# A change to a kernel

A Trainium2 kernel in raw Bass. Each change is traced through the code before it is run; then its result is given, and at the end why.

## The inputs

From the reference program:

~~~python
D_MODEL = 1024
BATCH = 1
SEQ = 2048
DEPTH = 1
D_MIX = D_MODEL
D_CONV = D_MIX // 2
D_REC = D_MIX - D_CONV
CONV_WIDTH = 31
REC_EXPAND = 128
REC_HEADS = D_REC // REC_EXPAND
REC_DK = REC_EXPAND
REC_DV = D_REC // REC_HEADS
CHUNK = 64
D_IN = 2 * D_CONV + 4 * D_REC
IN_SPLITS = (D_CONV, 2 * D_CONV, 2 * D_CONV + D_REC, 2 * D_CONV + 2 * D_REC, 2 * D_CONV + 3 * D_REC)
N_GROUPS = 4
EXPERTS_PER_GROUP = 8
N_EXPERTS = N_GROUPS * EXPERTS_PER_GROUP
TOP_K = 2
D_EXPERT = D_MODEL // 4
EXPERT_BLOCK = 128
EPS = 1e-6
kernel_name = "hybrid_conv_hgrn2_hmoe_adaln"
_drawn_inputs = setup_inputs
def setup_inputs(seed: int = 0) -> dict:
    key = jax.random.key(seed)
    ks = jax.random.split(key, 24)
    nrm = jax.random.normal
    f32 = jnp.float32
    L, D = DEPTH, D_MODEL
    return {
        "x": nrm(ks[0], (BATCH, SEQ, D), f32),
        "c": nrm(ks[1], (BATCH, D), f32),
        "w_ada": nrm(ks[2], (L, D, 6 * D), f32) * (0.5 * D ** -0.5),
        "b_ada": nrm(ks[3], (L, 6 * D), f32) * 0.01,
        "g_pre_mix": 1.0 + 0.01 * nrm(ks[4], (L, D), f32),
        "g_post_mix": 1.0 + 0.01 * nrm(ks[5], (L, D), f32),
        "w_in": nrm(ks[6], (L, D, D_IN), f32) * D ** -0.5,
        "dw_kernel": nrm(ks[7], (L, CONV_WIDTH, D_CONV), f32) * CONV_WIDTH ** -0.5,
        "dw_bias": nrm(ks[8], (L, D_CONV), f32) * 0.01,
        "conv_ln_gain": 1.0 + 0.01 * nrm(ks[9], (L, D_CONV), f32),
        "conv_ln_bias": nrm(ks[10], (L, D_CONV), f32) * 0.01,
        "lb_logits": nrm(ks[11], (L + 1, D_REC), f32) * 0.1,
        "rec_norm_gain": 1.0 + 0.01 * nrm(ks[12], (L, REC_DV), f32),
        "w_out": nrm(ks[13], (L, D_MIX, D), f32) * D_MIX ** -0.5,
        "g_pre_ffn": 1.0 + 0.01 * nrm(ks[14], (L, D), f32),
        "g_post_ffn": 1.0 + 0.01 * nrm(ks[15], (L, D), f32),
        "w_router_group": nrm(ks[16], (L, D, N_GROUPS), f32) * D ** -0.5,
        "b_router_group": nrm(ks[17], (L, N_GROUPS), f32) * 0.01,
        "w_router_expert": nrm(ks[18], (L, D, N_EXPERTS), f32) * D ** -0.5,
        "b_router_expert": nrm(ks[19], (L, N_EXPERTS), f32) * 0.01,
        "w_gate": nrm(ks[20], (L, N_EXPERTS, D, D_EXPERT), f32) * D ** -0.5,
        "w_up": nrm(ks[21], (L, N_EXPERTS, D, D_EXPERT), f32) * D ** -0.5,
        "w_down": nrm(ks[22], (L, N_EXPERTS, D_EXPERT, D), f32) * D_EXPERT ** -0.5,
    }
def setup_inputs(seed=0):
    import zlib
    import numpy as np
    out = dict(_drawn_inputs(seed))
    spreads = {}
    factors = {'g_post_mix': 3.306,
     'dw_bias': 2.996,
     'conv_ln_gain': 3.862,
     'conv_ln_bias': 3.623,
     'lb_logits': 3.434,
     'rec_norm_gain': 3.389,
     'g_post_ffn': 8.0,
     'b_router_expert': 2.958}
    for name, (base, spread) in spreads.items():
        noise = np.random.default_rng([zlib.crc32(name.encode()), seed]).standard_normal(out[name].shape)
        drawn = base * np.exp(spread * noise) if base else spread * noise
        out[name] = __import__('jax').numpy.asarray(drawn.astype(out[name].dtype))
    for name, factor in factors.items():
        out[name] = (out[name] * factor).astype(out[name].dtype)
    return out
~~~

## The kernel

This version passes the check below. Parts that the changes do not touch are left out, as marked.

~~~python
import concourse.bass as bass
from concourse import mybir
from contextlib import ExitStack
F32 = mybir.dt.float32
F32R = mybir.dt.float32r
I32 = mybir.dt.int32
U32 = mybir.dt.uint32
BF16 = mybir.dt.bfloat16
ALU = mybir.AluOpType
ACT = mybir.ActivationFunctionType
AX = mybir.AxisListType
P = 128
D = 1024
KD = D // P
SEQ = 2048
DC = 512
NCH = DC // P
NH = 4
CW = 31
HALO = CW - 1
T = 512
NB = SEQ // T
NT = T // P
CH = 64
NTILES = SEQ // P
NG, NEG = 4, 8
NE = NG * NEG
# ... lines 28 to 30 left out
NBLK = 64
MINBLK = 2 * SEQ // P
WSLOTS = 3
TAB = NBLK + 2
# ... lines 35 to 46 left out
def wait_apart(eng, sem, value, passed):
    eng.wait_ge(sem, value)
    eng.sem_inc(passed, 1)
class Chain:
    def __init__(self, eng, sem, base=0):
        self.eng, self.sem, self.base, self.n = eng, sem, base, 0
    def step(self, ins):
        ins.then_inc(self.sem, 1)
        self.n += 1
# ... lines 56 to 60 left out
def mixer_phase(nc, ap, c):
    with ExitStack() as ctx:
        sb = lambda n, s, d=F32: ctx.enter_context(nc.sbuf_tensor(n, s, d))
        def sem(n):
            c.mixer_sems.append(ctx.enter_context(nc.semaphore(n)))
            return c.mixer_sems[-1]
        col = lambda n, k: c.cols[:, VEC[n][0] + k:VEC[n][0] + k + 1]
        def overlaid(name, shape):
            with nc.sbuf_tensor(name, shape, F32) as values:
# ... lines 70 to 114 left out
        mod_step, diag_ready, row_done, bias_ready = (
            sem(n) for n in ("mod_step", "diag_ready", "row_done", "bias_ready"))
# ... lines 117 to 129 left out
        y_cleared = sem("y_cleared")
        pool_passed, dve_passed, sp_passed = c.pool_passed, sem("dve_passed"), c.sp_passed
# ... lines 132 to 138 left out
        oT_psum, yT_rec, yT_conv = sem("oT_psum"), sem("yT_rec"), sem("yT_conv")
# ... lines 140 to 146 stand in the diff
        NPIECE = 12
        GATE, Q, FG, VI, GG = DC, 2 * DC, 3 * DC, 4 * DC, 5 * DC
        PIECES = [((j * P, P), (GATE + j * P, P)) for j in range(NCH)]
# ... lines 150 to 159 left out
        diag = [yt[:, 1, 0:512], yt[:, 1, 512:D]]
# ... lines 161 to 212 left out
        def _(sp):
# ... lines 214 to 241 left out
            sp.wait_ge(proj_ready, NB * AU)
            load_ada(sp, 10)
            sp.wait_ge(ada_summed, 8)
            load_ada(sp, 11)
        @block.gpsimd
# ... lines 247 to 252 stand in the diff
                else:
# ... lines 254 to 258 left out
                for w in ws:
                    g = tile_no(t, w)
                    rows = slice(g * P, (g + 1) * P)
                    pool.wait_ge(x1_ready, g + 1)
# ... lines 263 to 270 stand in the diff
                        load_residual(t, w + 2)
            ch = Chain(pool, mask_step)
            ch.step(nc.gpsimd.memset(c.ident[:], 0.0))
            ch.step(nc.gpsimd.memset(c.ones[:], 1.0))
# ... lines 275 to 278 left out
            ch.step(nc.gpsimd.affine_select(out=c.ident[:], in_=c.ident[:], compare_op=ALU.not_equal, fill=1.0,
                                            base=0, pattern=[[-1, P]], channel_multiplier=1))
            ch.step(nc.gpsimd.affine_select(out=c.causal[:], in_=c.causal[:], compare_op=ALU.is_ge, fill=0.0,
                                            base=0, pattern=[[1, P]], channel_multiplier=-1))
            ch.sync()
# ... lines 284 to 289 stand in the diff
                           allow_slow_non_contiguous=True).then_inc(route_in, 16)
            pool.dma_start(c.wroute[:, :, NG:NR],
                           ap["w_router_expert"][0].rearrange("(k p) n -> p k n", p=P)).then_inc(route_in, 16)
            pool.dma_start(c.brow[0:1, 0:NG], ap["b_router_group"]).then_inc(route_in, 16)
            pool.dma_start(c.brow[0:1, NG:NR], ap["b_router_expert"]).then_inc(route_in, 16)
# ... lines 295 to 304 left out
            pool.wait_ge(ada_summed, 7)
# ... lines 306 to 313 stand in the diff
# ... lines 314 to 734 left out
        def _(dve):
# ... lines 736 to 739 left out
            def ada_sums(m, halves=(0, 1)):
                if m in (2, 5):
                    dve.wait_ge(proj_ready, AU if m == 2 else NB * AU)
                for half in halves:
                    p = 2 * m + half
                    dve.wait_ge(*ada_load(p))
                    for k in range(4):
# ... lines 747 to 749 left out
                        else:
                            mod_chain.sync()
                            ins = V.scalar_tensor_tensor(out=ada_acc[m], in0=w, scalar=factor, in1=ada_acc[m],
# ... lines 753 to 764 left out
            def rest_of_input(t, i):
                dve.wait_ge(hT_split, t * NT + i + 1)
                tok = slice(i * P, (i + 1) * P)
                V.tensor_tensor(hT_rest[:, :, tok], hT[:, :, tok], hT_high[:, :, tok].bitcast(F32),
                                ALU.subtract).then_inc(hT_ready, 1)
# ... lines 770 to 772 left out
            def conv(t):
# ... lines 774 to 778 left out
                def taps(pair, w0, w1):
                    for w in range(w0, w1):
                        for j in pair:
# ... lines 782 to 787 left out
                            else:
                                dve.wait_ge(conv_step, done[j])
                                ins = V.scalar_tensor_tensor(out=cv[:, j], in0=u[:, j, w:w + T], scalar=tap, in1=cv[:, j],
# ... lines 791 to 1021 left out
            for t in range(NB):
                conv(t)
                if t == 0:
                    dve.wait_ge(ada_cols_done, 3)
                    mod_chain.link(V.tensor_tensor(m_of(3), pT[:, 3 * KD:4 * KD], b_ada_of(3), ALU.add))
                    dve.sem_inc(mod_ready, 1)
                steps(t)
            steps(NB)
def routing_phase(nc, ap, c):
# ... lines 1031 to 1222 stand in the diff
            for i in (0, 2):
                last = V.tensor_scalar(col[:, i:i + 1], col[:, i:i + 1], float(NE - 1), None, ALU.min)
# ... lines 1225 to 1228 left out
            L(V.scalar_tensor_tensor(out=col[:, 2:3], in0=third[:], scalar=float(-NE * WSLOTS), in1=col[:, 2:3], op0=ALU.mult, op1=ALU.add))
            at = 0
            for i, n in enumerate((NE, NE, TAB)):
# ... lines 1232 to 1245 stand in the diff
    eng.dma_start(c.wgu[:, s, :, FE:2 * FE], w("w_up")).then_inc(c.gu_in[s], 16)
def load_down(eng, ap, c, e, s):
    eng.dma_start(c.wd[:, s], ap["w_down"][0][bass.ds(e, 1)].rearrange("a (k p) n -> p (a k) n", p=P)).then_inc(c.wd_in[s], 16)
def expert_phase(nc, ap, c):
    with ExitStack() as ctx:
        sb = lambda n, s, d=F32: ctx.enter_context(nc.sbuf_tensor(n, s, d))
        sem = lambda n: ctx.enter_context(nc.semaphore(n))
        psum = lambda n: ctx.enter_context(nc.psum_tensor(n, [P, 512], F32))
        QK = 2
        NQ = KD // QK
        xg = c.xg
        x_high = sb("x_high", [P, KD, P], F32R)
        with nc.sbuf_tensor("x_raw", [P, KD, P], F32) as x_raw:
            pass
        x_rest = sb("x_rest", [P, KD, P], F32R)
        w_high, w_rest = sb("w_high", [P, KD, 2 * FE], F32R), sb("w_rest", [P, KD, 2 * FE], F32R)
# ... lines 1262 to 1277 stand in the diff
        quarter_done, silu_ready, hh_ready = sem("quarter_done"), sem("silu_ready"), sem("hh_ready")
        h_turned, hT_ready, y_ready, y_saved = sem("h_turned"), sem("hT_e"), sem("y_e"), sem("y_saved")
        y_stored = [sem("y_stored0"), sem("y_stored1")]
        pool_passed, sp_passed = c.pool_passed, c.sp_passed
# ... lines 1282 to 1284 left out
        def rank_of(eng, b):
            both = eng.value_load(c.block_rank[0:1, bass.ds(b, 1)], min_val=0, max_val=NE * WSLOTS - 1)
            return both % NE, both // NE
        @block.sync
        def _(sp):
            expert_at = lambda r: sp.value_load(c.rank_expert[0:1, bass.ds(r, 1)], min_val=0, max_val=NE - 1)
            end_of = lambda r: sp.value_load(c.rank_end[0:1, bass.ds(r, 1)], min_val=0, max_val=NBLK)
            def announce(loaded, landed, n):
                sp.wait_ge(landed, n)
                sp.sem_inc(loaded, 1)
            def next_gate_up(r, s):
                e = expert_at(r + WSLOTS)
                wait_apart(sp, w_rest_ready, 4 * end_of(r) + 1, sp_passed)
                load_gate_up(sp, ap, c, e, s)
            def next_down(r, s):
# ... lines 1300 to 1308 stand in the diff
                announce(down_loaded, c.wd_in[s], 16 * turn)
# ... lines 1310 to 1323 left out
            ROUNDS = NTILES // 2
            gate_up_landed(0, 0, 1)
# ... lines 1326 to 1345 stand in the diff
                pool.indirect_dma_start(c.row_weight[:, s:s + 1], None, ap["weight"], bass.IndirectOffsetOnAxis(assigned[:, s:s + 1], 0),
                                        bounds_check=2 * SEQ - 1, oob_is_err=False).then_inc(weight_in[s], 16)
            def store(b, s, before):
                nc.gpsimd.tensor_copy(places[:, s:s + 1], c.block_place[:, bass.ds(b, 1)]).then_inc(place_copied, 1)
                pool.wait_ge(place_copied, b + 1)
                wait_apart(pool, y_saved, 2 * b + 3, pool_passed)
                if before is not None:
# ... lines 1353 to 1360 stand in the diff
            pool.wait_ge(c.weight_stored, 16)
# ... lines 1362 to 1364 left out
            for s in range(2):
                wait_apart(pool, x_turned, 2 * s + 6, pool_passed)
# ... lines 1367 to 1383 left out
        def _(pe):
# ... lines 1385 to 1413 left out
            def turn_hidden(b):
                pe.wait_ge(hh_ready, b + 1)
# ... lines 1416 to 1425 stand in the diff
# ... lines 1426 to 1440 left out
        def _(act):
# ... lines 1442 to 1447 left out
            def empty_turned(b):
                act.wait_ge(x_turned, 2 * b + 1)
                if not (isinstance(b, int) and b == 0):
                    act.wait_ge(quarter_done, 4 * b - 2)
                for k in range(4):
                    last = A(x_raw[:, k, :], pt[0][:, k * P:(k + 1) * P], ACT.Identity, scale=c.scale2[:, k:k + 1], bias=c.shift2[:, k:k + 1])
                last.then_inc(x_raw_act, 1)
            def round_input(b, half):
                act.wait_ge((x_raw_act, x_raw_dve)[half], b + 1)
                A(x_high[:, 4 * half:4 * half + 4, :], x_raw[:, 4 * half:4 * half + 4, :], ACT.Copy).then_inc(x_high_ready, 1)
# ... lines 1458 to 1462 left out
            def save(b, s, half, times):
# ... lines 1464 to 1467 left out
# ... lines 1468 to 1479 stand in the diff
            round_weights(1, slot, 1)
            empty_turned(1)
            round_input(1, 0)
# ... lines 1483 to 1507 left out
        def _(dve):
            V = nc.vector
            def rest_of_weights(b, slot, q):
                dve.wait_ge(w_high_ready, 4 * b + q + 1)
                part = slice(QK * q, QK * q + QK)
                V.tensor_tensor(w_rest[:, part, :], c.wgu[:, bass.ds(slot, 1), part, :].rearrange("p a k n -> p (a k) n"),
                                w_high[:, part, :].bitcast(F32), ALU.subtract).then_inc(w_rest_ready, 1)
            def empty_turned(b):
                dve.wait_ge(x_turned, 2 * b + 2)
                if not (isinstance(b, int) and b == 0):
                    dve.wait_ge(quarter_done, 4 * b)
                for j in range(4):
                    k = 4 + j
                    last = V.tensor_scalar(x_raw[:, k, :], pt[1][:, j * P:(j + 1) * P], c.scale2[:, k:k + 1], c.shift2[:, k:k + 1], ALU.mult, ALU.add)
                last.then_inc(x_raw_dve, 1)
            def rest_of_input(b, half):
                dve.wait_ge(x_high_ready, 2 * b + half + 1)
                part = slice(4 * half, 4 * half + 4)
                V.tensor_tensor(x_rest[:, part, :], x_raw[:, part, :], x_high[:, part, :].bitcast(F32), ALU.subtract).then_inc(x_rest_ready, 1)
# ... lines 1527 to 1529 left out
            def save_hidden(b):
# ... lines 1531 to 1548 stand in the diff
            empty_turned(1)
            gated(0, 0)
            rest_of_input(1, 0)
# ... lines 1552 to 1573 left out
        sb = lambda n, s, d=F32: ctx.enter_context(nc.sbuf_tensor(n, s, d))
        sem = c.sem
        RING = 8
# ... lines 1577 to 1624 left out
def build(nc, ap, out):
    c = Kept()
    c.mixer_sems = []
    with ExitStack() as ctx:
        sb = lambda n, s, d=F32: ctx.enter_context(nc.sbuf_tensor(n, s, d))
        c.ident, c.ones, c.causal = (sb(n, [P, P]) for n in ("ident", "ones", "causal"))
        c.cols = sb("cols", [P, NVEC])
# ... lines 1632 to 1637 stand in the diff
        ap["xn"] = nc.dram_tensor("xn_dram", (SEQ, D), F32, kind=DEBUG_KIND).ap()
        ap["y"] = nc.dram_tensor("y_dram", (SEQ + P, D), F32, kind="Internal").ap()
        ap["weight"] = nc.dram_tensor("weight_dram", (2 * SEQ, 1), F32, kind="Internal").ap()
# ... lines 1641 to 1652 left out
        c.x1_all, c.grow2 = sb("x1_all", [P, NTILES, D]), sb("grow2", [P, D])
        c.sem = lambda n: ctx.enter_context(nc.semaphore(n))
        c.x1_in = c.sem("x1_in")
        with ExitStack() as moe:
            eb = lambda n, s, d=F32: moe.enter_context(nc.sbuf_tensor(n, s, d))
            c.block_token, c.block_assign = eb("block_token", [P, TAB], I32), eb("block_assign", [P, TAB], I32)
# ... lines 1659 to 1665 stand in the diff
# ... lines 1666 to 1670 left out
DEBUG_KIND = "Internal"
# ... lines 1672 to 1685 left out
~~~

## The check

Each version is built for the chip and then run in the instruction-level simulator with its race detector on. The run must end, and the outputs must be finite and agree with the reference within bounds. A version can fail by a data race, a semaphore race, a deadlock, NaN or inf, wrong values, a read of memory that it has not written, or a refusal by the build. The simulator fills memory that was never written with NaN and refuses most reads of bytes that still belong to an earlier tile.

## Change 1, to the kernel above

~~~diff
--- before.py
+++ after.py
@@ -140,7 +140,7 @@
         a_norm, a_out, a_ln = (sem(n) for n in ("a_norm", "a_out", "a_ln"))
         conv_step, q_gated, ke_ready, y_normed, diff_ready = (
             sem(n) for n in ("conv_step", "q_gated", "ke_ready", "y_normed", "diff_ready"))
-        CONV_STEPS, MASK_STEPS = NCH * CW + 2 * NCH, 10
+        CONV_STEPS, MASK_STEPS = NCH * CW + 2 * NCH, 11
         block = ctx.enter_context(nc.Block())
         x_d, x1_d, xn_d = ap["x"][0], ap["x1"], ap["xn"]
         w_d = ap["w_in"][0].rearrange("(k p) n -> p k n", p=P)
@@ -247,6 +247,9 @@
         def _(pool):
             def load_residual(t, w):
                 pool.dma_start(xres[:, w % 2], x_d[tile_no(t, w) * P:tile_no(t, w) * P + P, :]).then_inc(res_in[w % 2], 16)
+            def clear_y(g):
+                pool.dma_start(ap["y"][g * P:(g + 1) * P, :].rearrange("p (a n) -> p a n", n=64),
+                               c.zeros[:].unsqueeze(1).to_broadcast([P, D // 64, 64])).then_inc(y_cleared, 16)
             def store(t, ws):
                 if t < NB:
                     pool.wait_ge(proj_ready, (t + 1) * AU)
@@ -263,8 +266,10 @@
                     pool.dma_start(x1_d[rows, :], yt[:, w % 2]).then_inc(x1_stored[w % 2], 16)
                     pool.wait_ge(xn_ready, g + 1)
                     pool.dma_start(xn_d[rows, :], xres[:, w % 2]).then_inc(xn_stored[w % 2], 16)
-                    pool.dma_start(ap["y"][rows, :].rearrange("p (a n) -> p a n", n=64),
-                                   c.zeros[:].unsqueeze(1).to_broadcast([P, D // 64, 64])).then_inc(y_cleared, 16)
+                    if t < NB:
+                        clear_y(g)
+                        if t == NB - 1 and w < 3:
+                            clear_y(NTILES - 2 + w)
                     if w + 2 in ws:
                         pool.wait_ge(rT_ready, 2 * g + 2)
                         pool.wait_ge(xn_stored[w % 2], t * 32 + 16 * (w // 2))
@@ -284,6 +289,7 @@
             ch.step(nc.gpsimd.memset(c.causal[0:CH, CH:P], 0.0))
             ch.step(nc.gpsimd.memset(c.restart[:].rearrange("p (n k) -> p n k", k=CH)[:, :, 0:1], 0.0))
             ch.step(nc.gpsimd.memset(c.zeros[:], 0.0))
+            ch.step(nc.gpsimd.iota(c.first8[:], [[1, NEG]], base=0, channel_multiplier=0, allow_small_or_imprecise_dtypes=True))
             ch.sync()
             assert ch.n == MASK_STEPS
             pool.dma_start(c.wroute[:, :, 0:NG], ap["w_router_group"][0].rearrange("(k p) n -> p k n", p=P),
@@ -306,8 +312,6 @@
             pool.dma_start(wo[:], ap["w_out"][0].rearrange("(k p) n -> p k n", p=P)).then_inc(wo_in, 16)
             for t in range(NB + 1):
                 store(t, [w for w in range(NT) if present("y", (w,), t)])
-            pool.dma_start(ap["y"][SEQ:SEQ + P, :].rearrange("p (a n) -> p a n", n=64),
-                           c.zeros[:].unsqueeze(1).to_broadcast([P, D // 64, 64])).then_inc(y_cleared, 16)
             for s in x1_stored + xn_stored:
                 pool.wait_ge(s, NB * 32)
             pool.wait_ge(y_cleared, (NTILES + 1) * 16)
@@ -1031,192 +1035,196 @@
     with ExitStack() as ctx:
         sb = lambda n, s, d=F32: ctx.enter_context(nc.sbuf_tensor(n, s, d))
         sem = lambda n: ctx.enter_context(nc.semaphore(n))
+        psum = lambda n: ctx.enter_context(nc.psum_tensor(n, [P, 512], F32))
         BIG = 1e30
         NA = 2 * NTILES
-        lane, blk = sb("lane", [P, P]), sb("blk", [P, TAB])
-        assign, blkrow = sb("assign", [P, NA]), sb("blkrow", [P, 16])
+        GROUP = 8
+        lane, blk, turn_of = sb("lane", [P, P], BF16), sb("blk", [P, TAB], BF16), sb("turn_of", [P, NA], BF16)
         here, after, beyond = sb("here", [P, 1]), sb("after", [P, 1]), sb("beyond", [P, 1])
         weight, weight_turned = sb("weight", [P, 2, NTILES]), sb("weight_turned", [NA, P])
-        tri, one16 = sb("tri16", [P, P], BF16), sb("one16", [P, P], BF16)
-        trif = sb("trif", [P, P])
-        t16 = [sb(f"t16_{i}", [P, NTILES]) for i in range(12)]
+        behind, one16 = sb("behind16", [P, P], BF16), sb("one16", [P, P], BF16)
+        behindf, restart = sb("behindf", [P, P]), sb("expert_start", [P, NE, NTILES], BF16)
+        t16 = [sb(f"t16_{i}", [P, NTILES]) for i in range(10)]
         g4 = [sb(f"g4_{i}", [P, NTILES, NG]) for i in range(3)]
-        e8 = [sb(f"e8_{i}", [P, NTILES, NEG]) for i in range(6)]
-        big = [sb(f"big{i}", [P, NTILES, NE]) for i in range(4)]
-        hot = sb("hot", [P, NTILES, NE], BF16)
-        cum = sb("cum", [P, NTILES + 1, NE], BF16)
-        x32 = [sb(f"x32_{i}", [P, NE]) for i in range(4)]
-        cmp_ = sb("cmp", [P, TAB, NE])
-        destf, rowi, blki = sb("destf", [P, NA]), sb("rowi", [P, NA], I32), sb("blki", [P, NA], I32)
-        rowf, blkf = sb("rowf", [P, NA]), sb("blkf", [P, NA])
-        RING = 8
-        at_row, at_blk = sb("at_row", [P, RING, P]), sb("at_blk", [P, RING, TAB])
-        dest = sb("dest", [P, 2, NTILES], I32)
+        e8 = [sb(f"e8_{i}", [P, NTILES, NEG]) for i in range(7)]
+        by_group = sb("by_group", [P, NTILES, NE])
+        picked, ranked = sb("picked", [P, 2, NE, NTILES]), sb("ranked", [P, NE, NTILES])
+        hot, cum = sb("hot", [P, NE, NTILES], BF16), sb("cum", [P, NE, NTILES], BF16)
+        padded_int, padded, ends, starts = sb("padded_int", [P, NE], I32), sb("padded", [P, NE]), sb("ends", [P, NE]), sb("starts", [P, NE])
+        destf, dest = sb("destf", [P, NA]), sb("dest", [P, NA], I32)
+        parts_int, parts = sb("parts_int", [P, 2, NA], I32), sb("parts", [P, 2, NA], BF16)
+        at_row, at_blk = sb("at_row", [P, NA, P], BF16), sb("at_blk", [P, NA, 2, TAB], BF16)
+        assign = sb("assign", [P, TAB])
+        counted, block_end, spare = sb("counted", [P, NE]), sb("block_end", [P, NE]), sb("spare", [P, 1])
         listed, rank, upto = sb("listed", [P, NE]), sb("rank", [P, NE]), [sb(f"upto{i}", [P, NE]) for i in range(3)]
         col, total, third = sb("col", [P, 3]), sb("total", [P, 1], I32), sb("third", [P, 1], I32)
         spread = sb("spread", [P, 2 * NE + TAB])
-        pr = ctx.enter_context(nc.psum_tensor("prank", [P, 512], F32))
-        pc = ctx.enter_context(nc.psum_tensor("pcount", [P, 512], F32))
-        pi = ctx.enter_context(nc.psum_tensor("pindex", [P, 512], F32))
-        pw = ctx.enter_context(nc.psum_tensor("pweight", [P, 512], F32))
-        pk = ctx.enter_context(nc.psum_tensor("pranks", [P, 512], F32))
-        iota_done, tri_done, dve_step = sem("iota_done"), sem("tri_done"), sem("route_step")
+        diag = sb("gain_diag", [P, KD, P])
+        pr, pc, pi, pw, pk = psum("prank"), psum("pcount"), psum("pindex"), psum("pweight"), psum("pranks")
+        pg = [psum("pgain0"), psum("pgain1")]
+        fill_done, iota_done, cast_done, dve_step = sem("fill_done"), sem("iota_done"), sem("cast_done"), sem("route_step")
         group_in, group_exp, expert_in, expert_exp = sem("group_in"), sem("group_exp"), sem("expert_in"), sem("expert_exp")
-        row_ready, onehot_ready, fourth_ready = sem("row_ready"), sem("onehot_ready"), sem("fourth_ready")
-        hot_ready, rank_ready, onehot_used = sem("hot_ready"), sem("rank_ready"), sem("onehot_used")
+        equal_ready, place_ready, row_ready, index_ready = sem("equal_ready"), sem("place_ready"), sem("row_ready"), sem("index_ready")
+        hot_ready, rank_ready, token_ready, xg_cleared = sem("hot_ready"), sem("rank_ready"), sem("token_ready"), sem("xg_cleared")
         spread_ready, ranks_ready = sem("spread_ready"), sem("ranks_ready")
         weight_ready, weight_psum, weight_saved = sem("weight_ready"), sem("weight_psum"), sem("weight_saved")
+        diag_ready, gain_psum = sem("diag2_ready"), sem("gain_psum")
         block = ctx.enter_context(nc.Block())
         @block.sync
         def _(sp):
             for e in range(WSLOTS):
                 load_gate_up(sp, ap, c, e, e)
                 load_down(sp, ap, c, e, e)
+            for n in range(NTILES // 2):
+                sp.dma_start(c.x1_all[:, 2 * n:2 * n + 2], ap["x1"][2 * n * P:(2 * n + 2) * P, :]
+                             .rearrange("(t p) n -> p t n", p=P)).then_inc(c.x1_in, 16)
             numbers = [s.num for s in c.mixer_sems]
             assert numbers == list(range(numbers[0], numbers[-1] + 1))
             sp.sem_clear(range(numbers[0], numbers[-1] + 1))
         @block.gpsimd
         def _(pool):
-            io = lambda out, n, **k: nc.gpsimd.iota(out, [[1, n]], base=0, allow_small_or_imprecise_dtypes=True, **k)
-            io(lane[:], P, channel_multiplier=0)
-            io(blk[:], TAB, channel_multiplier=0)
-            nc.gpsimd.iota(blkrow[:], [[P, 16]], base=0, channel_multiplier=0, allow_small_or_imprecise_dtypes=True)
-            nc.gpsimd.iota(assign[:], [[P, NA]], base=-2 * SEQ, channel_multiplier=1, allow_small_or_imprecise_dtypes=True)
+            io = lambda out, n, first=0, by=0: nc.gpsimd.iota(out, [[1, n]], base=first, channel_multiplier=by, allow_small_or_imprecise_dtypes=True)
+            nc.gpsimd.memset(restart[:], 1.0).then_inc(fill_done, 1)
+            nc.gpsimd.memset(behindf[:], 0.0).then_inc(fill_done, 1)
+            pool.wait_ge(fill_done, 2)
+            nc.gpsimd.affine_select(out=behindf[:], in_=behindf[:], compare_op=ALU.is_gt, fill=-1.0,
+                                    base=0, pattern=[[1, P]], channel_multiplier=-1)
+            nc.gpsimd.memset(restart[:, :, 0:1], 0.0)
             nc.gpsimd.iota(here[:], [[0, 1]], base=0, channel_multiplier=1, allow_small_or_imprecise_dtypes=True)
             nc.gpsimd.iota(beyond[:], [[0, 1]], base=SEQ, channel_multiplier=1, allow_small_or_imprecise_dtypes=True)
             nc.gpsimd.iota(after[:], [[0, 1]], base=1, channel_multiplier=1, allow_small_or_imprecise_dtypes=True)
-            nc.gpsimd.memset(trif[:], 1.0).then_inc(tri_done, 1)
-            pool.wait_ge(tri_done, 1)
-            nc.gpsimd.affine_select(out=trif[:], in_=trif[:], compare_op=ALU.is_gt, fill=0.0,
-                                    base=0, pattern=[[1, P]], channel_multiplier=-1).then_inc(iota_done, 1)
+            io(lane[:], P)
+            io(blk[:], TAB)
+            io(turn_of[:], NA, -NA).then_inc(iota_done, 1)
             nc.gpsimd.memset(c.row_weight[:], 0.0)
-            nc.gpsimd.memset(c.xg[:].rearrange("p a n -> p (a n)"), 0.0)
-            pool.wait_ge(row_ready, 1)
-            for n in range(3, NA, 4):
-                if n >= RING:
-                    pool.wait_ge(onehot_used, (n - RING) // 4 + 1)
-                nc.gpsimd.tensor_scalar(at_blk[:, n % RING], blk[:], blkf[:, n:n + 1], assign[:, n:n + 1],
-                                        ALU.is_equal, ALU.mult).then_inc(fourth_ready, 1)
+            nc.gpsimd.memset(c.xg[:].rearrange("p a n -> p (a n)"), 0.0).then_inc(xg_cleared, 1)
+            pool.wait_ge(xg_cleared, 1)
+            pool.wait_ge(token_ready, 1)
+            for s in range(2):
+                fetch_rows(nc, pool, ap, c, s, s, s + 1)
         @block.scalar
         def _(act):
+            A = nc.scalar.activation
+            for k in range(KD):
+                last = A(diag[:, k], c.ident[:], ACT.Copy, scale=c.gcol[:, KD + k:KD + k + 1])
+            last.then_inc(diag_ready, 1)
             act.wait_ge(group_in, 1)
-            nc.scalar.activation(g4[1][:], g4[0][:], ACT.Exp).then_inc(group_exp, 1)
+            A(g4[1][:], g4[0][:], ACT.Exp).then_inc(group_exp, 1)
+            act.wait_ge(iota_done, 1)
+            A(behind[:], behindf[:], ACT.Copy)
+            A(one16[:], c.ones[:], ACT.Copy).then_inc(cast_done, 1)
             act.wait_ge(expert_in, 1)
-            nc.scalar.activation(e8[2][:], e8[1][:], ACT.Exp)
-            nc.scalar.activation(t16[5][:], t16[4][:], ACT.Exp).then_inc(expert_exp, 1)
+            A(e8[2][:], e8[1][:], ACT.Exp)
+            A(t16[5][:], t16[4][:], ACT.Exp).then_inc(expert_exp, 1)
+            for r in range(2):
+                act.wait_ge(gain_psum, r + 1)
+                A(c.grow2[:, r * 512:(r + 1) * 512], pg[r][:], ACT.Copy)
+            for q in range(NA // GROUP):
+                part = slice(GROUP * q, GROUP * q + GROUP)
+                act.wait_ge(equal_ready, q + 1)
+                A(at_blk[:, part, 0], at_blk[:, part, 0], ACT.Copy, scale=here[:]).then_inc(place_ready, 1)
             act.wait_ge(weight_psum, 1)
-            nc.scalar.activation(weight_turned[:], pw[0:NA, 0:P], ACT.Copy).then_inc(weight_saved, 1)
+            A(weight_turned[:], pw[0:NA, 0:P], ACT.Copy).then_inc(weight_saved, 1)
             act.wait_ge(weight_saved, 1)
             act.dma_start(ap["weight"].rearrange("(t p) a -> t (p a)", p=P), weight_turned[:]).then_inc(c.weight_stored, 16)
-            act.wait_ge(c.weight_stored, 16)
         @block.tensor
         def _(pe):
+            flat = lambda a: a.rearrange("p e t -> p (e t)")
+            pe.wait_ge(diag_ready, 1)
+            for r in range(2):
+                nc.tensor.matmul(pg[r][:], c.ones[:], diag[:, 4 * r:4 * r + 4].rearrange("p a b -> p (a b)"),
+                                 start=True, stop=True).then_inc(gain_psum, 1)
+            pe.wait_ge(cast_done, 1)
+            pe.wait_ge(hot_ready, 1)
+            nc.tensor.matmul(pr[:], behind[:], flat(hot[:]), start=True, stop=False)
+            nc.tensor.matmul(pr[:], one16[:], flat(cum[:]), start=False, stop=True)
+            nc.tensor.matmul(pc[:, 0:NE], one16[:], cum[:, :, NTILES - 1], start=True, stop=True).then_inc(rank_ready, 1)
+            for n in range(NA):
+                if n % GROUP == 0:
+                    pe.wait_ge(place_ready, n // GROUP + 1)
+                    pe.wait_ge(row_ready, n // GROUP + 1)
+                last = nc.tensor.matmul(pi[:, 0:2 * TAB], at_row[:, n], at_blk[:, n].rearrange("p a b -> p (a b)"),
+                                        start=(n == 0), stop=(n == NA - 1))
+            last.then_inc(index_ready, 1)
+            pe.wait_ge(spread_ready, 1)
+            nc.tensor.matmul(pk[:, 0:2 * NE + TAB], c.ones[:], spread[:], start=True, stop=True).then_inc(ranks_ready, 1)
             pe.wait_ge(weight_ready, 1)
             nc.tensor.transpose(pw[0:NA, 0:P], weight[:].rearrange("p k t -> p (k t)"), c.ident[:]).then_inc(weight_psum, 1)
-            pe.wait_ge(hot_ready, 1)
-            flat = lambda a: a.rearrange("p t e -> p (t e)")
-            nc.tensor.matmul(pr[:], tri[:], flat(hot[:]), start=True, stop=False)
-            nc.tensor.matmul(pr[:], one16[:], flat(cum[:, 0:NTILES]), start=False, stop=True)
-            nc.tensor.matmul(pc[:, 0:NE], one16[:], cum[:, NTILES], start=True, stop=True).then_inc(rank_ready, 1)
-            for n in range(NA):
-                if n % 4 == 0:
-                    pe.wait_ge(onehot_ready, n // 4 * 3 + 3)
-                    pe.wait_ge(fourth_ready, n // 4 + 1)
-                last = nc.tensor.matmul(pi[:, 0:TAB], at_row[:, n % RING], at_blk[:, n % RING], start=(n == 0), stop=(n == NA - 1))
-                if n % 4 == 3:
-                    last.then_inc(onehot_used, 1)
-            pe.wait_ge(spread_ready, 1)
-            nc.tensor.matmul(pk[:, 0:2 * NE + TAB], c.ones[:], spread[:], start=True, stop=True).then_inc(ranks_ready, 1)
         @block.vector
         def _(dve):
             V = nc.vector
             L = Chain(dve, dve_step).link
             bc = lambda a, n: a.unsqueeze(2).to_broadcast([P, a.shape[1], n])
-            dve.wait_ge(iota_done, 1)
-            L(V.tensor_copy(tri[:], trif[:]))
-            L(V.tensor_copy(one16[:], c.ones[:]))
             def first_max(vals, best, diff, cand, index, onehot, n):
                 L(V.tensor_reduce(best[:], vals, axis=AX.X, op=ALU.max))
                 L(V.tensor_tensor(diff[:], vals, bc(best[:], n), ALU.subtract))
                 L(V.tensor_scalar(cand[:], diff[:], 0.0, -64.0, ALU.is_ge, ALU.mult))
-                L(V.tensor_tensor(cand[:], cand[:], lane[:, 0:n].unsqueeze(1).to_broadcast([P, NTILES, n]), ALU.add))
+                L(V.tensor_tensor(cand[:], cand[:], c.first8[:, 0:n].unsqueeze(1).to_broadcast([P, NTILES, n]), ALU.add))
                 L(V.tensor_reduce(index[:], cand[:], axis=AX.X, op=ALU.min))
                 L(V.tensor_tensor(onehot[:], cand[:], bc(index[:], n), ALU.is_equal))
             gl = c.logits[:, :, 0:NG]
             first_max(gl, t16[0], g4[0], g4[1], t16[1], g4[2], NG)
             dve.sem_inc(group_in, 1)
-            dve.wait_ge(group_exp, 1)
-            L(V.tensor_reduce(t16[2][:], g4[1][:], axis=AX.X, op=ALU.add))
-            L(V.reciprocal(t16[2][:], t16[2][:]))
             el = c.logits[:, :, NG:NR].rearrange("p t (g e) -> p t g e", g=NG)
-            b4 = big[0][:].rearrange("p t (g e) -> p t g e", g=NG)
-            L(V.tensor_tensor(b4, el, g4[2][:].unsqueeze(3).to_broadcast([P, NTILES, NG, NEG]), ALU.mult))
-            L(V.tensor_reduce(e8[0][:], big[0][:].rearrange("p t (g e) -> p t e g", g=NG), axis=AX.X, op=ALU.add))
-            first_max(e8[0][:], t16[3], e8[1], e8[2], t16[1], e8[3], NEG)
+            b4 = by_group[:].rearrange("p t (g e) -> p t g e", g=NG)
+            in_group = g4[2][:].unsqueeze(3).to_broadcast([P, NTILES, NG, NEG])
+            L(V.tensor_tensor(b4, el, in_group, ALU.mult))
+            L(V.tensor_reduce(e8[0][:], by_group[:].rearrange("p t (g e) -> p t e g", g=NG), axis=AX.X, op=ALU.add))
+            first_max(e8[0][:], t16[3], e8[1], e8[6], t16[1], e8[3], NEG)
             L(V.scalar_tensor_tensor(out=e8[0][:], in0=e8[3][:], scalar=-BIG, in1=e8[0][:], op0=ALU.mult, op1=ALU.add))
-            first_max(e8[0][:], t16[6], e8[5], e8[2], t16[1], e8[4], NEG)
+            first_max(e8[0][:], t16[6], e8[5], e8[6], t16[1], e8[4], NEG)
             L(V.tensor_tensor(t16[4][:], t16[6][:], t16[3][:], ALU.subtract))
             dve.sem_inc(expert_in, 1)
-            dve.wait_ge(expert_exp, 1)
-            L(V.tensor_reduce(t16[7][:], e8[2][:], axis=AX.X, op=ALU.add))
-            L(V.reciprocal(t16[7][:], t16[7][:]))
-            L(V.tensor_tensor(t16[8][:], t16[5][:], t16[7][:], ALU.mult))
-            L(V.tensor_tensor(t16[9][:], t16[8][:], t16[7][:], ALU.add))
-            L(V.reciprocal(t16[9][:], t16[9][:]))
-            L(V.tensor_tensor(t16[9][:], t16[9][:], t16[2][:], ALU.mult))
-            L(V.tensor_tensor(weight[:, 0], t16[7][:], t16[9][:], ALU.mult))
-            V.tensor_tensor(weight[:, 1], t16[8][:], t16[9][:], ALU.mult).then_inc(weight_ready, 1)
+            both, one_of = e8[5], lambda e: e[:].unsqueeze(2).to_broadcast([P, NTILES, NG, NEG])
+            by_tile = lambda a: a.rearrange("p (g e) t -> p t g e", g=NG)
+            L(V.tensor_tensor(both[:], e8[3][:], e8[4][:], ALU.add))
+            L(V.tensor_tensor(by_tile(hot[:]), in_group, one_of(both), ALU.mult))
+            dve.wait_ge(iota_done, 1)
+            L(V.tensor_tensor_scan(cum[:].rearrange("p e t -> p (e t)"), restart[:].rearrange("p e t -> p (e t)"),
+                                   hot[:].rearrange("p e t -> p (e t)"), 0.0, ALU.mult, ALU.add))
+            dve.sem_inc(hot_ready, 1)
             for k in range(2):
-                L(V.tensor_tensor(big[k][:].rearrange("p t (g e) -> p t g e", g=NG),
-                                  g4[2][:].unsqueeze(3).to_broadcast([P, NTILES, NG, NEG]),
-                                  e8[3 + k][:].unsqueeze(2).to_broadcast([P, NTILES, NG, NEG]), ALU.mult))
-            L(V.tensor_tensor(hot[:], big[0][:], big[1][:], ALU.add))
-            L(V.memset(cum[:, 0], 0.0))
-            for i in range(NTILES):
-                L(V.tensor_tensor(cum[:, i + 1], cum[:, i], hot[:, i], ALU.add))
-            dve.sem_inc(hot_ready, 1)
+                L(V.tensor_tensor(by_tile(picked[:, k]), in_group, one_of(e8[3 + k]), ALU.mult))
             dve.wait_ge(rank_ready, 1)
-            L(V.tensor_copy(x32[0][:], pc[:, 0:NE]))
-            c3 = cmp_[:].rearrange("p a b -> p (a b)")[:, 0:NE * 16].rearrange("p (e m) -> p e m", e=NE)
-            L(V.tensor_tensor(c3, bc(x32[0][:], 16), blkrow[:].unsqueeze(1).to_broadcast([P, NE, 16]), ALU.is_gt))
-            L(V.tensor_reduce(x32[1][:], c3, axis=AX.X, op=ALU.add))
-            L(V.tensor_tensor_scan(x32[2][:], c.ones[:, 0:NE], x32[1][:], 0.0, ALU.mult, ALU.add))
-            L(V.tensor_tensor(x32[3][:], x32[2][:], x32[1][:], ALU.subtract))
-            L(V.tensor_scalar(x32[3][:], x32[3][:], float(P), None, ALU.mult))
-            L(V.tensor_tensor(big[2][:], pr[:].rearrange("p (t e) -> p t e", e=NE),
-                              x32[3][:].unsqueeze(1).to_broadcast([P, NTILES, NE]), ALU.add))
-            for k in range(2):
-                L(V.tensor_tensor(big[3][:], big[2][:], big[k][:], ALU.mult))
-                L(V.tensor_reduce(destf[:, k * NTILES:(k + 1) * NTILES], big[3][:], axis=AX.X, op=ALU.add))
-            L(V.tensor_copy(dest[:].rearrange("p k t -> p (k t)"), destf[:]))
-            di = dest[:].rearrange("p k t -> p (k t)")
-            L(V.tensor_scalar(blki[:], di, 7, None, ALU.arith_shift_right))
-            L(V.tensor_scalar(rowi[:], di, P - 1, None, ALU.bitwise_and))
-            L(V.tensor_copy(blkf[:], blki[:]))
-            L(V.tensor_copy(rowf[:], rowi[:]))
-            dve.sem_inc(row_ready, 1)
-            for n in range(0, NA, 4):
-                if n >= RING:
-                    dve.wait_ge(onehot_used, (n - RING) // 4 + 1)
-                at = n % RING
-                V.tensor_tensor(at_row[:, at:at + 4], lane[:].unsqueeze(1).to_broadcast([P, 4, P]),
-                                bc(rowf[:, n:n + 4], P), ALU.is_equal)
-                for j in range(3):
-                    V.tensor_scalar(at_blk[:, at + j], blk[:], blkf[:, n + j:n + j + 1], assign[:, n + j:n + j + 1],
-                                    ALU.is_equal, ALU.mult).then_inc(onehot_ready, 1)
-            counted, ends = x32[1], x32[2]
-            L(V.tensor_scalar(total[:], ends[:, NE - 1:NE], 1.0, None, ALU.add))
+            L(V.tensor_scalar(padded_int[:], pc[:, 0:NE], float(P - 1), None, ALU.add))
+            L(V.tensor_scalar(padded_int[:], padded_int[:], -P, None, ALU.bitwise_and))
+            L(V.tensor_copy(padded[:], padded_int[:]))
+            L(V.tensor_tensor_scan(ends[:], c.ones[:, 0:NE], padded[:], 0.0, ALU.mult, ALU.add))
+            L(V.tensor_tensor(starts[:], ends[:], padded[:], ALU.subtract))
+            L(V.tensor_tensor(ranked[:], pr[:].rearrange("p (e t) -> p e t", e=NE), bc(starts[:], NTILES), ALU.add))
+            L(V.tensor_tensor(picked[:], picked[:], ranked[:].unsqueeze(1).to_broadcast([P, 2, NE, NTILES]), ALU.mult))
+            L(V.tensor_reduce(destf[:].rearrange("p (k t) -> p k t", k=2), picked[:].rearrange("p k e t -> p k t e"), axis=AX.X, op=ALU.add))
+            L(V.tensor_copy(dest[:], destf[:]))
+            V.tensor_scalar(parts_int[:, 0], dest[:], P - 1, None, ALU.bitwise_and)
+            L(V.tensor_scalar(parts_int[:, 1], dest[:], 7, None, ALU.arith_shift_right))
+            L(V.tensor_copy(parts[:], parts_int[:]))
+            for q in range(NA // GROUP):
+                part = slice(GROUP * q, GROUP * q + GROUP)
+                L(V.tensor_tensor(at_blk[:, part, 0], blk[:].unsqueeze(1).to_broadcast([P, GROUP, TAB]),
+                                  bc(parts[:, 1, part], TAB), ALU.is_equal))
+                V.tensor_tensor(at_blk[:, part, 1], at_blk[:, part, 0], bc(turn_of[:, part], TAB), ALU.mult).then_inc(equal_ready, 1)
+                V.tensor_tensor(at_row[:, part], lane[:].unsqueeze(1).to_broadcast([P, GROUP, P]),
+                                bc(parts[:, 0, part], P), ALU.is_equal).then_inc(row_ready, 1)
+            L(V.tensor_scalar(counted[:], padded[:], 1.0 / P, None, ALU.mult))
+            L(V.tensor_scalar(block_end[:], ends[:], 1.0 / P, None, ALU.mult))
+            L(V.tensor_scalar(total[:], block_end[:, NE - 1:NE], 1.0, None, ALU.add))
             L(V.tensor_scalar(total[:], total[:], 1, None, ALU.arith_shift_right))
-            L(V.scalar_tensor_tensor(out=x32[0][:, 0:1], in0=total[:], scalar=2.0, in1=ends[:, NE - 1:NE], op0=ALU.mult, op1=ALU.subtract))
+            dve.wait_ge(index_ready, 1)
+            L(V.tensor_scalar(assign[:], pi[:, TAB:2 * TAB], float(P), float(2 * SEQ), ALU.mult, ALU.add))
+            L(V.tensor_tensor(c.block_assign[:], assign[:], pi[:, 0:TAB], ALU.add))
+            L(V.tensor_scalar(c.block_token[:], c.block_assign[:], 2 * SEQ + SEQ - 1, None, ALU.bitwise_and))
+            dve.sem_inc(token_ready, 1)
+            L(V.tensor_scalar(c.block_place[:], c.block_token[:], beyond[:], None, ALU.min))
+            L(V.scalar_tensor_tensor(out=spare[:], in0=total[:], scalar=2.0, in1=block_end[:, NE - 1:NE], op0=ALU.mult, op1=ALU.subtract))
             V.tensor_scalar(c.rounds[:], total[:], -1.0, None, ALU.add)
-            L(V.tensor_tensor(counted[:, NE - 1:NE], counted[:, NE - 1:NE], x32[0][:, 0:1], ALU.add))
-            L(V.tensor_tensor(ends[:, NE - 1:NE], ends[:, NE - 1:NE], x32[0][:, 0:1], ALU.add))
+            V.tensor_tensor(counted[:, NE - 1:NE], counted[:, NE - 1:NE], spare[:], ALU.add)
+            L(V.tensor_tensor(block_end[:, NE - 1:NE], block_end[:, NE - 1:NE], spare[:], ALU.add))
             L(V.tensor_scalar(listed[:], counted[:], 1.0, None, ALU.min))
             L(V.memset(listed[:, 0:WSLOTS], 1.0))
             L(V.tensor_tensor_scan(rank[:], c.ones[:, 0:NE], listed[:], 0.0, ALU.mult, ALU.add))
             V.tensor_scalar(upto[0][:], rank[:], here[:], None, ALU.is_le)
             V.scalar_tensor_tensor(out=upto[1][:], in0=rank[:], scalar=after[:], in1=counted[:], op0=ALU.is_le, op1=ALU.mult)
-            L(V.scalar_tensor_tensor(out=upto[2][:], in0=ends[:], scalar=here[:], in1=listed[:], op0=ALU.is_le, op1=ALU.mult))
+            L(V.scalar_tensor_tensor(out=upto[2][:], in0=block_end[:], scalar=here[:], in1=listed[:], op0=ALU.is_le, op1=ALU.mult))
             for i in range(2):
                 V.tensor_reduce(col[:, i:i + 1], upto[i][:], axis=AX.X, op=ALU.add)
             L(V.tensor_reduce(col[:, 2:3], upto[2][:], axis=AX.X, op=ALU.add))
@@ -1232,14 +1240,27 @@
                 last = V.tensor_scalar(spread[:, at:at + n], c.ident[:, 0:n], col[:, i:i + 1], None, ALU.mult)
                 at += n
             last.then_inc(spread_ready, 1)
+            dve.wait_ge(group_exp, 1)
+            dve.wait_ge(expert_exp, 1)
+            L(V.tensor_reduce(t16[2][:], g4[1][:], axis=AX.X, op=ALU.add))
+            L(V.reciprocal(t16[2][:], t16[2][:]))
+            L(V.tensor_reduce(t16[7][:], e8[2][:], axis=AX.X, op=ALU.add))
+            L(V.reciprocal(t16[7][:], t16[7][:]))
+            L(V.tensor_tensor(t16[8][:], t16[5][:], t16[7][:], ALU.mult))
+            L(V.tensor_tensor(t16[9][:], t16[8][:], t16[7][:], ALU.add))
+            L(V.reciprocal(t16[9][:], t16[9][:]))
+            L(V.tensor_tensor(t16[9][:], t16[9][:], t16[2][:], ALU.mult))
+            L(V.tensor_tensor(weight[:, 0], t16[7][:], t16[9][:], ALU.mult))
+            V.tensor_tensor(weight[:, 1], t16[8][:], t16[9][:], ALU.mult).then_inc(weight_ready, 1)
             dve.wait_ge(ranks_ready, 1)
             V.tensor_copy(c.rank_expert[:], pk[:, 0:NE])
             V.tensor_copy(c.rank_end[:], pk[:, NE:2 * NE])
             V.tensor_copy(c.block_rank[:], pk[:, 2 * NE:2 * NE + TAB])
-            dve.wait_ge(onehot_used, NA // 4)
-            L(V.tensor_scalar(c.block_assign[:], pi[:, 0:TAB], float(2 * SEQ), None, ALU.add))
-            L(V.tensor_scalar(c.block_token[:], c.block_assign[:], 2 * SEQ + SEQ - 1, None, ALU.bitwise_and))
-            L(V.tensor_scalar(c.block_place[:], c.block_token[:], beyond[:], None, ALU.min))
+def fetch_rows(nc, pool, ap, c, b, s, n):
+    nc.gpsimd.tensor_copy(c.rows[:, s:s + 1], c.block_token[:, bass.ds(b, 1)]).then_inc(c.row_copied, 1)
+    wait_apart(pool, c.row_copied, n, c.pool_passed)
+    pool.indirect_dma_start(c.xg[:, s], None, ap["xn"], bass.IndirectOffsetOnAxis(c.rows[:, s:s + 1], 0),
+                            bounds_check=SEQ - 1, oob_is_err=False).then_inc(c.xg_in[s], 16)
 def load_gate_up(eng, ap, c, e, s):
     w = lambda name: ap[name][0][bass.ds(e, 1)].rearrange("a (k p) n -> p (a k) n", p=P)
     eng.dma_start(c.wgu[:, s, :, 0:FE], w("w_gate")).then_inc(c.gu_in[s], 16)
@@ -1262,16 +1283,14 @@
         sg, hh = sb("sg", [P, FE]), sb("hh", [P, FE])
         hT = sb("hTe", [P, FE // P, P])
         yb = sb("yb", [P, 2, D])
-        diag = yb[:, 0].rearrange("p (a b) -> p a b", a=KD)
-        rows, places, assigned = (sb(n, [P, 2], I32) for n in ("rows", "places", "assigned"))
-        diag_ready, row_done = sem("diag2_ready"), sem("row2_done")
+        places, assigned = (sb(n, [P, 2], I32) for n in ("places", "assigned"))
         pt = [psum("pt0"), psum("pt1")]
         pgu = [psum("pgu0"), psum("pgu1")]
         ph = psum("ph")
         py = [psum("py0"), psum("py1")]
         gate_up_loaded, down_loaded = sem("gate_up_loaded"), sem("down_loaded")
         assigned_copied, weight_in = sem("assigned_copied"), [sem("weight_in0"), sem("weight_in1")]
-        place_copied, row_copied, xg_in = sem("place_copied"), sem("row_copied"), [sem("xg_in0"), sem("xg_in1")]
+        place_copied, xg_in = sem("place_copied"), c.xg_in
         x_turned, x_raw_act, x_raw_dve = sem("x_turned"), sem("x_raw_act"), sem("x_raw_dve")
         x_high_ready, x_rest_ready = sem("x_high_ready"), sem("x_rest_ready")
         w_high_ready, w_rest_ready = sem("w_high_ready"), sem("w_rest_ready")
@@ -1300,9 +1319,6 @@
                 e = expert_at(r + WSLOTS)
                 wait_apart(sp, y_ready, 2 * end_of(r) + 1, sp_passed)
                 load_down(sp, ap, c, e, s)
-            def load_x1(n):
-                sp.dma_start(c.x1_all[:, bass.ds(2 * n, 2)], ap["x1"][bass.ds(2 * n * P, 2 * P), :]
-                             .rearrange("(t p) n -> p t n", p=P)).then_inc(c.x1_in, 16)
             def gate_up_landed(r, s, turn):
                 announce(gate_up_loaded, c.gu_in[s], 32 * turn)
             def down_landed(r, s, turn):
@@ -1326,20 +1342,14 @@
             down_landed(0, 0, 1)
             for s in range(WSLOTS):
                 serve(s, s, 1)
-            load_x1(0)
             with sp.Fori(1, ROUNDS) as g:
                 for s in range(WSLOTS):
                     serve(g * WSLOTS + s, s, g + 1)
-                load_x1(g)
             for r in range(ROUNDS * WSLOTS, NE):
                 serve(r, r % WSLOTS, r // WSLOTS + 1)
         @block.gpsimd
         def _(pool):
-            def fetch(b, s, n):
-                nc.gpsimd.tensor_copy(rows[:, s:s + 1], c.block_token[:, bass.ds(b, 1)]).then_inc(row_copied, 1)
-                wait_apart(pool, row_copied, n, pool_passed)
-                pool.indirect_dma_start(xg[:, s], None, ap["xn"], bass.IndirectOffsetOnAxis(rows[:, s:s + 1], 0),
-                                        bounds_check=SEQ - 1, oob_is_err=False).then_inc(xg_in[s], 16)
+            fetch = lambda b, s, n: fetch_rows(nc, pool, ap, c, b, s, n)
             def fetch_weight(b, s):
                 nc.gpsimd.tensor_copy(assigned[:, s:s + 1], c.block_assign[:, bass.ds(b, 1)]).then_inc(assigned_copied, 1)
                 wait_apart(pool, assigned_copied, b + 1, pool_passed)
@@ -1353,8 +1363,6 @@
                     wait_apart(pool, y_stored[1 - s], before, pool_passed)
                 pool.indirect_dma_start(ap["y"], bass.IndirectOffsetOnAxis(places[:, s:s + 1], 0), yb[:, s], None,
                                         compute_op=ALU.add).then_inc(y_stored[s], 16)
-            for s in range(2):
-                fetch(s, s, s + 1)
             for s in range(2):
                 wait_apart(pool, x_turned, 2 * s + 2, pool_passed)
                 fetch(2 + s, s, s + 3)
@@ -1416,10 +1424,6 @@
                 for k in range(FE // P):
                     last = nc.tensor.transpose(ph[:, k * P:(k + 1) * P], hh[:, k * P:(k + 1) * P], c.ident[:])
                 last.then_inc(h_turned, 1)
-            pe.wait_ge(diag_ready, 1)
-            for r in range(2):
-                last = nc.tensor.matmul(py[r][:], c.ones[:], diag[:, 4 * r:4 * r + 4].rearrange("p a b -> p (a b)"), start=True, stop=True)
-            last.then_inc(row_done, 1)
             pe.sem_inc(y_ready, 1)
             turn(0, 0, 1)
             turn(1, 1, 1)
@@ -1468,12 +1472,12 @@
                 A(yb[:, s, half * 512:(half + 1) * 512], py[half][:], ACT.Copy, scale=c.row_weight[:, s:s + 1]).then_inc(y_saved, 1)
             act.sem_inc(y_saved, 1)
             e, slot = rank_of(act, 0)
+            empty_turned(0)
+            round_input(0, 0)
+            round_input(0, 1)
             act.wait_ge(gate_up_loaded, e + 1)
             for q in range(NQ):
                 round_weights(0, slot, q)
-            empty_turned(0)
-            round_input(0, 0)
-            round_input(0, 1)
             e, slot = rank_of(act, 1)
             act.wait_ge(gate_up_loaded, e + 1)
             round_weights(1, slot, 0)
@@ -1531,18 +1535,12 @@
                 dve.wait_ge(h_turned, b + 1)
                 V.tensor_copy(hT[:].rearrange("p a b -> p (a b)"), ph[:, 0:FE]).then_inc(hT_ready, 1)
             dve.sem_inc(w_rest_ready, 1)
-            for k in range(KD):
-                last = V.tensor_scalar(diag[:, k], c.ident[:], c.gcol[:, KD + k:KD + k + 1], None, ALU.mult)
-            last.then_inc(diag_ready, 1)
+            empty_turned(0)
+            rest_of_input(0, 0)
+            rest_of_input(0, 1)
             _, slot = rank_of(dve, 0)
             for q in range(NQ):
                 rest_of_weights(0, slot, q)
-            empty_turned(0)
-            rest_of_input(0, 0)
-            rest_of_input(0, 1)
-            dve.wait_ge(row_done, 1)
-            for r in range(2):
-                V.tensor_copy(c.grow2[:, r * 512:(r + 1) * 512], py[r][:])
             _, slot = rank_of(dve, 1)
             rest_of_weights(1, slot, 0)
             rest_of_weights(1, slot, 1)
@@ -1632,6 +1630,7 @@
         c.epsc = sb("epsc", [P, 1])
         c.scale1, c.shift1, c.scale2, c.shift2 = (sb(n, [P, KD]) for n in ("scale1", "shift1", "scale2", "shift2"))
         c.gcol = sb("gcol", [P, 2 * KD])
+        c.first8 = sb("first8", [P, NEG])
         c.logits = sb("logits", [P, NTILES, NR])
         c.pool_passed, c.sp_passed = (ctx.enter_context(nc.semaphore(n)) for n in ("pool_passed", "sp_passed"))
         ap["x1"] = nc.dram_tensor("x1_dram", (SEQ, D), F32, kind=DEBUG_KIND).ap()
@@ -1659,7 +1658,8 @@
             c.block_place, c.row_weight = eb("block_place", [P, TAB], I32), eb("row_weight", [P, 2])
             c.weight_stored = c.sem("weight_stored")
             c.block_rank, c.rank_expert, c.rank_end = eb("block_rank", [P, TAB], I32), eb("rank_expert", [P, NE], I32), eb("rank_end", [P, NE], I32)
-            c.rounds = eb("rounds", [P, 1], I32)
+            c.rounds, c.rows = eb("rounds", [P, 1], I32), eb("rows", [P, 2], I32)
+            c.row_copied, c.xg_in = c.sem("row_copied"), [c.sem("xg_in0"), c.sem("xg_in1")]
             c.wgu = eb("wgu", [P, WSLOTS, KD, 2 * FE])
             c.wd = eb("wd", [P, WSLOTS, FE // P, D])
             c.xg = eb("xg", [P, 2, D])
~~~

### Trace

1. Hunks in order.
- `MASK_STEPS` 10 to 11.
- New `clear_y(g)`: Pool DMA, `c.zeros` to `ap["y"]`, `y_cleared`.
- `store`: clears only for `t < NB`, plus tiles `NTILES - 2 + w`.
- Pool `iota` into new `c.first8`.
- The trailing clear of `y[SEQ:SEQ+P]` is removed.
- `routing_phase` rewritten: bf16 one-hots, layout `[P, NE, NTILES]`, seven PSUM tensors, `x1_all` loads on SP, first two row fetches on Pool, `grow2` built here.
- Weight arithmetic moves after `spread_ready`; new `fetch_rows`.
- `expert_phase` loses `diag`, `rows`, `diag_ready`, `row_done`, `load_x1`, the first fetches and the `py` matmuls; `empty_turned(0)` moves ahead of the weight rounding on ACT and DVE.
- `build`: `c.first8`, `c.rows`, `c.row_copied`, `c.xg_in`.

2. Mask chain. One `ch.step` is added and the constant rises by one. `ch.sync()` follows, and the first read of `c.first8` is a phase later, on DVE. The count agrees.

3. Clears of `y`. The wait is `(NTILES + 1) * 16` = 272, so 17 clears. `tile_no` and `present` are left out. The old loop made 16 clears over t = 0..4. The extras at t = 3, w = 0, 1, 2 are tiles 14, 15, 16 (rows 2048..2175, inside `SEQ + P`). The total is 17 when t = 4 holds two tiles, which fits `NTILES - 2`; the printed lines do not contradict it.

4. Space. PSUM: `pr, pc, pi, pw, pk`, two `pg` = 7 banks of 8. `pi[:, 0:132]` fits a bank. SBUF removed: `cmp_` 8448 B, `big` 8192 B, rings 4096 + 2112 B. Added: `at_row` 8192 B, `at_blk` 8448 B, `diag` 4096 B, `picked` 4096 B, `ranked` and `by_group` 2048 B each, `restart` 1024 B. Growth is a few KiB and the total cannot be formed.

5. Pool neighbours. `memset(restart)` and `memset(behindf)` each raise `fill_done`, and `pool.wait_ge(fill_done, 2)` precedes `affine_select` and the second `restart` memset. Closed. `iota_done` now rides only on the last `iota` (`turn_of`); before, it rode on the last instruction as well. The Trainium skill, "GPSIMD Engine Reference", says an instruction completes when all eight cores are done and each core's queue is in order; every earlier write sits on each core ahead of `turn_of`. Readers: ACT waits `iota_done` before `behindf`; DVE waits it before the scan on `restart`, and `lane`, `blk`, `turn_of` come later. The fetch writes `c.xg` after `xg_cleared`.

6. Group softmax buffers. `first_max(gl, t16[0], g4[0], g4[1], ...)` reads `g4[1]` last in a linked step, then `group_in`. ACT writes `g4[1]`; DVE reads it only after `group_exp`, and touches `g4[2]` alone in between. No overlap.

7. Expert softmax. `cand` is now `e8[6]`, so ACT's write of `e8[2]` meets no DVE use. ACT reads `e8[1]` and `t16[4]` after `expert_in`; DVE then writes `both = e8[5]`, a different tile. `expert_exp` rides on the second Exp and DVE waits for it before reading `e8[2]`.

8. Ranks. `affine_select` keeps 0.0 where column − partition > 0 and fills −1 elsewhere, so `behind[p, m]` = −1 for p ≥ m. The scan computes state·`restart` + `hot`, reset at t = 0: an inclusive count, at most 16 per partition, exact in bf16. `pr[m, e, t]` = Σp `cum` − Σ(p≥m) `hot` = earlier tiles plus tokens p < m of tile t, as before. PE waits `cast_done` and `hot_ready`. `pc` reads `cum[:, :, 15]`, step 16 along the row, giving the totals.

9. Padding. count + 127, then `bitwise_and` with −128: count 0 gives 0, 128 gives 128, 129 gives 256. The immediate −128 is a raw pattern in bit mode; how the builder encodes a negative immediate is not printed. `counted` and `block_end` divide by 128 exactly. `parts_int[:, 0]` is unlinked, `parts_int[:, 1]` linked; `Chain.link` is left out, and the linked step is the later DVE instruction.

10. One-hot loop, q = 0. DVE writes `at_blk[:, 0:8, 0]` (linked), then reads it to write slot 1 and raises `equal_ready` to 1 on completion. ACT waits 1 and scales slot 0 in place by `here`, after the DVE read. PE waits `place_ready` and `row_ready` ≥ 1. Slot 1 reaches PE through `equal_ready`, ACT, `place_ready`. For q = 3 all values are 4, rows 24:32; nothing is reused. Values: p ≤ 127, turn −32..−1, exact in bf16. `assign` = 128·(n−32) + 4096, plus p = 128n + p; empty rows give 4096. This equals the old result.

11. PSUM banks. DVE reads `pc`, `pr` after `rank_ready` while PE writes `pi`; DVE reads `pi` after `index_ready` while PE moves to `pk`. ACT reads `pg[0]` at `gain_psum` 1 while PE writes `pg[1]`. Each DVE instruction has one PSUM input.

12. Fetch moved into routing. `c.block_token` is linked, then `token_ready`. Pool copies column s, waits `row_copied` ≥ s+1 and issues the gather. `row_copied` ends at 2; the expert phase continues with n = 3, 4. DVE later only reads `block_token`. `xg_in` lives in `build`, so the waits in `turn` (left out) see the same counts. `ap["xn"]` was awaited at the end of the mixer phase. Does a gather outlive its phase's memory? It uses `c.rows` and `c.xg`, both allocated in `build`.

13. Removed wait `act.wait_ge(c.weight_stored, 16)`. It followed the DMA that reads `weight_turned`, an `sb` tensor of `routing_phase`. Now ACT issues that DMA as its last instruction and nothing in the routing phase waits on `c.weight_stored`. The ExitStack frees `weight_turned`, and `expert_phase` allocates from the same base.

14. Which bytes? Ahead of `weight_turned`: `lane` 256 B, `blk` 132 B, `turn_of` 64 B, three 4 B columns, `weight` 128 B. So `weight_turned` (512 B, partitions 0..31) starts near 0.6 to 0.7 KiB from the base. The first expert tensor, `x_high`, is 4096 B from that base and covers it, in its first half (k = 1, 2). The allocator's lines are not printed, but any expert tensor placed there and first written with no wait for `weight_stored` ahead of it has the same exposure.

15. Who writes them? `round_input(0, 0)` on ACT writes `x_high[:, 0:4, :]`. Its waits: `x_raw_act`, from `empty_turned(0)`, from `x_turned`, from PE's `turn`, from `xg_in`. None includes `weight_stored`. The only printed wait, `pool.wait_ge(c.weight_stored, 16)`, stands after the fetches, and those wait on `x_turned`; ACT's first rounding does not depend on it. The Trainium skill, "DMA: Bandwidth & Descriptors", says only the full semaphore count shows a DMA finished; ACT issuing it orders nothing. The change also makes the gap shorter: the transpose is PE's last routing instruction, the rows are already fetched, and `round_input` now comes first. What the end of `nc.Block` does with DMAs in flight is not printed; the passing code carried an explicit wait here.

16. SP and reorderings. Eight `x1_all` loads give 128 on `x1_in`, as 1 + 7 did; destination lives in `build`. ACT: `empty_turned(0)`, `round_input`, then weights; DVE mirrors it, waiting `x_high_ready` 1, 2 then `w_high_ready`. No cycle. The removed `row_done` wait guarded `py` reads that are gone. `diag` is written by ACT and read after `diag_ready`, which rides on the last of eight.

17. Weighing. Counts, values and banks close, apart from the unseen `present` and the negative immediate, which could cause a hang or a refusal. The fault shown by printed lines is the DMA read of `weight_turned` left unordered against ACT's write into the reused bytes. The forecast is a data race at the first `round_input` of the expert phase; a report as stale tile bytes is the less likely form.

Verdict before the run: it fails with a data race (chance of passing: 40 in 100).

### Result

The version failed with a data race.

~~~text
RaceCondition: Single-core race (core 0)
WRITE(x_high) without proper synchronization with prior op READ(weight_turned) that updates weight_stored to 16, but this WRITE only waited on weight_stored >= 0. The prior op is SDMA packets on HWDGE queue of Activation (qActDynamicHW) engines 0,1,2,3,4,5,6,7,8,9,10,11,12,13,14,15 (#12 on engine 0).
Prior Instruction I-9435 : ACT DMACopy wait:S[weight_saved]>=1 out=[dt.float32@weight_dram_set:[[128, 32], [1, 128]]] in=[dt.float32@weight_turned_set:[[128, 32], [1, 128]]] queue=qActDynamicHW mode=Copy oob_is_err=True cce_op=AluOpType.bypass single_packet=False ant_dge_precooked=True  update:S[weight_stored]+=16
Current Instruction I-11184 : ACT Activation wait:S[x_raw_act]>=1 out=[dt.float32r@x_high_set:[[1024, 128], [1, 512]]] in=[dt.float32@x_raw_set:[[1024, 128], [1, 512]], 0, 1, 0] func=ActivationFunctionType.Copy  update:S[x_high_ready]++1
~~~

## Trying a fix

Steps 13 to 15 found this fault. The prior instruction, I-9435, is the ACT DMA reading `weight_turned` and raising `weight_stored` to 16. The current one, I-11184, is `round_input(0, 0)` writing `x_high` after only `x_raw_act` >= 1. A wait for 16 must precede the reuse.

~~~diff
--- before.py
+++ after.py
@@ -1128,4 +1128,5 @@
             act.wait_ge(weight_saved, 1)
             act.dma_start(ap["weight"].rearrange("(t p) a -> t (p a)", p=P), weight_turned[:]).then_inc(c.weight_stored, 16)
+            act.wait_ge(c.weight_stored, 16)
         @block.tensor
         def _(pe):
~~~

ACT now sees all 16 increments before it leaves the routing block, so the DMA has finished reading `weight_turned` before `x_high` is written there. The early row fetches use kept `c.rows` and `c.xg`. The wait adds no memory and no cycle, because the DMA is already issued, and Pool's later wait still finds 16. The risk is a fault that the race hid, in the negative immediate, the values or the left-out `present` counts. Chance of passing: 84 in 100.

The patched version passed the check.

The run confirms that ACT's restored wait closes the race and that no second fault lay behind it in the simulator; the patched version was not run on a chip. It cures the fault and gives up the overlap of the weight store with ACT's next phase. "After only `x_raw_act` >= 1" is false of ACT: `empty_turned(0)` had also made it wait on `x_turned`. The printed lines show no second place to mend.

## Why change 1 failed

The rule: an engine's write to a DMA's source bytes must be ordered after the DMA's completion, here by a wait for the DMA's full semaphore count, made by that engine or by one that it is ordered behind. The Trainium skill, "DMA: Bandwidth & Descriptors", states that the completion semaphore is the ordering an author has. Before the change, `act.wait_ge(c.weight_stored, 16)` gave it. A chip is exposed too: a late DMA would store `x_high` values as routing weights. How often the timing allows it is not run.

The trace in hindsight. Steps 13 to 15 decided it, and they hold. One detail of step 11 is false: PE does not write `pi` while DVE reads `pc` and `pr`, since its first `pi` matmul waits on `row_ready`, which DVE raises after those reads. Nor does PE write `pk` while DVE reads `pi`, since that matmul waits on `spread_ready`, which DVE raises after it has read `pi`. The step's finding of no bank clash stands.

Step 14 rested on a guessed allocator layout (592 B ahead, unpadded); the message confirms the overlap, not the offset. Step 15 rested on the left-out `turn` and on what the end of `nc.Block` does; the message shows that neither ordered the write after the DMA. Steps 3 and 9 rested on the unprinted `present`, `tile_no`, `Chain.link` and the encoding of `-P`; the patched version keeps those lines and passed, which settles them for the build and the simulator. On a chip they are not run.

To carry over. When a change removes the wait after a DMA at the end of a phase, check whether the DMA's SBUF source is freed with that phase, and whether every engine write to the reused bytes is still ordered after a wait for that DMA's full count, directly or through another engine.
